# A change to a kernel

A Trainium2 kernel in Tile. Each change is traced through the code before it is run; then its result is given, and at the end why.

## The inputs

From the reference program:

~~~python
D_MODEL = 1024
BATCH = 1
SEQ = 128
DEPTH = 1
DEC_BATCH = 1
DEC_SEQ = 1024
PAST_LEN = 128
GRID_W = 64
N_HEADS_A = 8
HEAD_K = 128
HEAD_V = 128
D_A = N_HEADS_A * HEAD_V
N_GROUPS_B = 4
GROUP_B = 128
D_B = N_GROUPS_B * GROUP_B
CHUNK = 32
EPS = 1e-6
SPLITS = (D_A, 2 * D_A, 3 * D_A, 4 * D_A, 5 * D_A, 5 * D_A + D_B, 5 * D_A + 2 * D_B,
          5 * D_A + 2 * D_B + D_MODEL)
D_IN = 5 * D_A + 2 * D_B + 2 * D_MODEL
kernel_name = "hgrn2_fnet_gated_diffusion_step"
_drawn_inputs = setup_inputs
def setup_inputs(seed: int = 0) -> dict:
    key = jax.random.key(seed)
    ks = jax.random.split(key, 16)
    D = D_MODEL
    f32 = jnp.float32
    return {
        "x_prompt": jax.random.normal(ks[0], (BATCH, SEQ, D), f32),
        "x_sample": jax.random.normal(ks[1], (DEC_BATCH, DEC_SEQ, D), f32),
        "state_hgrn": 0.3 * jax.random.normal(ks[2], (DEC_BATCH, DEPTH, 2, N_HEADS_A, HEAD_K, HEAD_V), f32),
        "c": jax.random.normal(ks[3], (DEC_BATCH, D), f32),
        "c_ctx": jax.random.normal(ks[4], (D,), f32),
        "norm_w": 1.0 + 0.01 * jax.random.normal(ks[5], (DEPTH, D), f32),
        "w_ada": 0.5 * D ** -0.5 * jax.random.normal(ks[6], (DEPTH, D, 3 * D), f32),
        "b_ada": 0.02 * jax.random.normal(ks[7], (DEPTH, 3 * D), f32),
        "w_in": D ** -0.5 * jax.random.normal(ks[8], (DEPTH, D, D_IN), f32),
        "lb_raw": 0.5 * jax.random.normal(ks[9], (DEPTH, 2, D_A), f32),
        "gnorm_w": 1.0 + 0.01 * jax.random.normal(ks[10], (DEPTH, D_A), f32),
        "w_pa": D_A ** -0.5 * jax.random.normal(ks[11], (DEPTH, D_A, D), f32),
        "w_pb": D_B ** -0.5 * jax.random.normal(ks[12], (DEPTH, D_B, D), f32),
        "w_o": D ** -0.5 * jax.random.normal(ks[13], (DEPTH, D, D), f32),
        "final_norm_w": 1.0 + 0.01 * jax.random.normal(ks[14], (D,), f32),
    }
def setup_inputs(seed=0):
    import zlib
    import numpy as np
    out = dict(_drawn_inputs(seed))
    spreads = {}
    factors = {'state_hgrn': 200.0, 'norm_w': 16.872, 'gnorm_w': 200.0, 'final_norm_w': 179.858}
    for name, (base, spread) in spreads.items():
        noise = np.random.default_rng([zlib.crc32(name.encode()), seed]).standard_normal(out[name].shape)
        drawn = base * np.exp(spread * noise) if base else spread * noise
        out[name] = __import__('jax').numpy.asarray(drawn.astype(out[name].dtype))
    for name, factor in factors.items():
        out[name] = (out[name] * factor).astype(out[name].dtype)
    return out
~~~

## The kernel

This version passes the check below. Parts that the changes do not touch are left out, as marked.

~~~python
from contextlib import ExitStack, contextmanager
from itertools import chain, cycle
import numpy as np
import concourse.bass as bass
import concourse.tile as tile
from concourse import mybir
from concourse._compat import with_exitstack
from concourse.masks import make_identity
F32 = mybir.dt.float32
F32R = mybir.dt.float32r
I32 = mybir.dt.int32
AF = mybir.ActivationFunctionType
ALU = mybir.AluOpType
PSUM = bass.MemoryType.PSUM
P = 128
D = 1024
KT = D // P
LC = 128
LS = 1024
T = LC + LS
NCH = T // P
TW = 384
NT = T // TW
NH = 8
NG = 4
DEPTH = 1
GRID_W = 64
ROWS = LS // GRID_W
EPS = 1e-6
LEVELS = (1, 2, 4, 8, 16)
LATE_V = (2, 3)
LATER = 60
AHEAD = 4
STEP = 6
LATE_GT = -10
POOL_ADD = (4, 4, 5)
DVE_MUL = ()
DVE_LO = (6,)
DVE_W = ()
DVE_2 = (4, 7)
SUMS = (0, 0, 0)
WARM2 = (0, 0, 0, 0, 1, 0)
WARM = (0, 0, 2, 1, 2, 2)
STARTUP = "X0 X1 X2 A0 E0 A1 A2 A3 S0 S1 M0 H0 J0 W0 Q0 R0 S2 M1 J1 I0 W1 H1 Q1 T0 R1 M2 H2 J2 W2 Q2 I1 R2 T1 M3 J3 I2 W3 H3 Q3 R3 T2 M4 H4 J4 I3 Q4 R4 T3 M5 H5 J5 I4 Q5 R5 T4 M6 H6 I5 J6 Q6 R6 T5 M7 H7 J7 Q7 I6 R7 T6 I7 T7"
EARLY = (1, 2, 4)
LATE = (8, 16)
GRAN = 8
PIECES = ((0, 640), (640, T))
PATTERN = ['VVVVVVVVEVVE', 'LVVELVVLEVVLVVLVVLFLFLFLF'] + 6 * ['LFEYLFYLFYELFLFLFLFLFL'] + ['LFYLFYLFYLFLFLFLFLFLF', 'YFYFYFF']
HW = T // 2
W0 = 1280
FA = 2 * T // GRAN
SW = HW // 2
H1W = 640
def view(ap, off, dims):
    return bass.AP(ap.tensor, ap.offset + off, [list(ap.ap[0])] + [list(d) for d in dims])
@with_exitstack
def diffusion_step(ctx: ExitStack, tc: tile.TileContext, xT, x_tok, w_pr, w_v, w_ada, w_ada_gt,
# ... lines 59 to 61 left out
    def pool(name, bufs, **kw):
        return tc.tile_pool(name=name, bufs=bufs, reuse_waits="tile", **kw)
    const = ctx.enter_context(pool("const", 1))
    dram = ctx.enter_context(tc.tile_pool(name="dram", bufs=1, space=bass.MemoryType.DRAM))
    banks = {}
    def open_psum(**bufs):
        stack = ExitStack()
        for tag, n in bufs.items():
            banks[tag] = stack.enter_context(pool("ps_" + tag, n, space=PSUM))
        return stack
    psum = open_psum(d=6, s=2)
    v_dr = dram.tile([NH, P, NCH, P], F32, name="v_dr")
    ya_dr = dram.tile([NH, P, T], F32, name="ya_dr")
    yb_dr = dram.tile([NG, P, T], F32, name="yb_dr")
    q_dr = dram.tile([NH, P, T], F32, name="q_dr")
    kk_dr = dram.tile([NH, P, 2, T], F32, name="kk_dr")
    qq_dr = dram.tile([NH, P, 2, T], F32, name="qq_dr")
    fa_dr = dram.tile([NH, P, 2 * T // GRAN + NCH * 32], F32, name="fa_dr")
    f_dr = dram.tile([NH, P, 2, T], F32, name="f_dr")
    gz_dr = dram.tile([NH, P, T], F32, name="gz_dr")
    u_dr = dram.tile([NG, P, T], F32, name="u_dr")
    yf_dr = dram.tile([NG, P, T], F32, name="yf_dr")
    pa_dr = dram.tile([KT, P, T], F32, name="pa_dr")
    pb_dr = dram.tile([KT, P, T], F32, name="pb_dr")
    gt_dr = dram.tile([2, D], F32, name="gt_dr")
    g_dr = dram.tile([2, KT, P, T], F32, name="g_dr")
    @contextmanager
    def later(n):
        p = tc.cur_priority
        tc.cur_priority = p + n
        yield
        tc.cur_priority = p + 1
    def dense_ps():
        return banks["d"].tile([P, 512], F32, tag="d", name="d_ps")
    def scan_ps(tag="s"):
        return banks[tag].tile([P, 512], F32, tag=tag, name=tag + "_ps")
    ident = const.tile([P, P], F32, name="ident")
    make_identity(nc, ident)
    ones = const.tile([P, P], F32, name="ones")
    nc.vector.memset(ones, 1.0)
    eps = const.tile([P, 1], F32, name="eps")
    nc.vector.memset(eps, EPS)
    small = const.tile([P, 64], F32, name="small")
# ... lines 105 to 107 left out
    pos = const.tile([P, 2 + 4 * (ROWS + GRID_W)], F32, name="pos")
# ... lines 109 to 112 left out
    m_i = const.tile([P, len(LEVELS), 32], I32, name="m_i")
    m_d = const.tile([P, 32], F32, name="m_d")
    lb = const.tile([P, 16], F32, name="lb")
    omlb = const.tile([P, 16], F32, name="omlb")
    lbw = const.tile([P, 4, 16], F32, name="lbw")
    mx, ex, sm, cs = (lbw[:, i, :] for i in range(4))
    nc.vector.tensor_copy(mx, lb_in)
    nc.vector.tensor_tensor(out=ex, in0=lb_in, in1=mx, op=ALU.subtract)
    nc.scalar.activation(ex, ex, AF.Exp)
    nc.vector.reciprocal(sm, ex)
    nc.vector.tensor_tensor(out=cs, in0=ex, in1=sm, op=ALU.mult)
    nc.vector.tensor_tensor(out=lb, in0=cs, in1=cs, op=ALU.subtract)
    nc.vector.tensor_scalar(out=omlb, in0=lb, scalar1=-1.0, scalar2=1.0, op0=ALU.mult, op1=ALU.add)
    sc = const.tile([P, KT, 2], F32, name="sc")
    nc.scalar.activation(sc, cv, AF.Sigmoid)
    nc.vector.tensor_tensor(out=sc, in0=sc, in1=cv, op=ALU.mult)
    b1 = const.tile([P, 8], F32, name="b1")
    nc.vector.tensor_scalar(out=b1, in0=b_col[:, 8:16], scalar1=1.0, scalar2=None, op0=ALU.add)
    std0 = const.tile([P, 1], F32, name="std0")
    nc.scalar.activation(std0, ex[:, 0:1], AF.Sqrt)
# ... lines 133 to 139 left out
    h1 = [[(ha if k < 4 else hb).tile([P, H1W], F32R, name=f"h1{p}{k}") for p in "hl"] for k in range(KT)]
    h2 = [[(b12 if k < 4 else hb).tile([P, HW], F32R, name=f"h2{p}{k}") for p in "hl"] for k in range(KT)]
    def h_at(k, a, b):
        x, o = (h1, 0) if b <= H1W else (h2, HW)
        return x[k][0][:, a - o:b - o], x[k][1][:, a - o:b - o]
    def load_w(src, n_kt, width, pool, raws=1, eng=nc.gpsimd, sfx="", bufs=None):
        raw = pool.tile([P, n_kt, width], F32, tag="wr", name="w_raw", bufs=raws)
        nc.sync.dma_start(raw, src)
        return split_w(raw, n_kt, width, pool, eng, sfx, bufs)
    def split_w(raw, n_kt, width, pool, eng=nc.gpsimd, sfx="", bufs=None):
        hi = pool.tile([P, n_kt, width], F32R, tag="wh" + sfx, name="w_hi", bufs=bufs)
        nc.scalar.copy(hi, raw)
        lo = pool.tile([P, n_kt, width], F32R, tag="wl" + sfx, name="w_lo", bufs=bufs)
        eng.tensor_tensor(out=lo, in0=raw, in1=hi.bitcast(F32), op=ALU.subtract)
        return hi, lo
    last_pe = []
    def queued(ins):
        if last_pe:
            tc.add_manual_dep(ins.ins, last_pe.pop().name,
                              mybir.DependencyInfo(mybir.DependencyClass.NoSync, mybir.DependencyReason.DATA),
                              reason="issue order")
        last_pe.append(ins.ins)
    def matmul(*args, **kw):
        queued(nc.tensor.matmul(*args, **kw))
    def transpose(*args, **kw):
        queued(nc.tensor.transpose(*args, **kw))
    def mm3(out, pairs, mm=nc.tensor.matmul, first=True, last=True):
        n = len(pairs)
        for i, (sh, sl_, mh, ml) in enumerate(pairs):
            mm(out, lhsT=sh, rhs=mh, start=first and i == 0, stop=False)
            mm(out, lhsT=sh, rhs=ml, start=False, stop=False)
            mm(out, lhsT=sl_, rhs=mh, start=False, stop=last and i == n - 1)
    with pool("st", 1, side="right") as st, pool("st2", 2, side="right") as st2:
        sc32 = st.tile([P, KT, 32], F32, name="sc32")
        nc.vector.memset(sc32, 0.0)
        nc.vector.tensor_copy(sc32[:, :, 0:2], sc)
        def gemv(out, wa, n):
            for k in range(KT):
                j = k % 4
                nc.tensor.matmul(out[32 * j:32 * j + 32, :n], lhsT=sc32[:, k, :], rhs=wa[:, k, :], start=k < 4, stop=k >= 4)
        xs = [st.tile([P, KT, TW], F32, name=f"xs{t}") for t in range(NT)]
        rstd = st.tile([P, T], F32, name="rstd")
        WAB = 4
        last_ada = []
        def load_ada(k):
            wa = st2.tile([P, KT, 2 * P], F32, tag="wa", name="wa", bufs=WAB)
            last_ada.append(nc.sync.dma_start(wa, w_ada[k]))
            return wa
        def statistics(t):
# ... lines 189 to 191 left out
            if mode == 0:
                ssum = st2.tile([P, TW], F32, name="ssum")
            for half in range(2):
                for k in range(4):
                    eng = nc.gpsimd if 4 * half + k >= POOL_ADD[t] else nc.vector
                    lat = xs[t][:, 4 * half + k, l0:].rearrange("p (r c) -> p r c", c=GRID_W)
                    if half == 0:
                        pe = prow[:, k, r0:r0 + nr].unsqueeze(2).broadcast_to([P, nr, GRID_W])
                    else:
                        pe = pcol[:, k, :].unsqueeze(1).broadcast_to([P, nr, GRID_W])
                    eng.tensor_tensor(out=lat, in0=lat, in1=pe, op=ALU.add)
                if half:
                    sq = vb.tile([P, KT, 2 * P], F32, tag=("wh", "wl", "wh")[t], name="sq2").rearrange("p k n -> p (k n)")
                    sq = sq[:, :4 * TW].rearrange("p (k t) -> p k t", t=TW)
                else:
                    sq = st2.tile([P, 4, TW], F32, name="sq", bufs=1)
                nc.scalar.activation(sq, xs[t][:, 4 * half:4 * half + 4, :], AF.Square)
                for _ in range(WARM2[2 * t + half]):
                    nc.tensor.matmul(warm[:, :TW], lhsT=ones, rhs=sq[:, 0, :], start=True, stop=True)
                if mode != 1:
                    nc.vector.tensor_tensor(out=sq[:, 0:2, :], in0=sq[:, 0:2, :], in1=sq[:, 2:4, :], op=ALU.add)
                if mode:
                    n = 4 if mode == 1 else 2
                    for c in range(3):
                        i = TW + 3 * half + c
                        for k in range(n):
                            nc.tensor.matmul(ms[:, i:i + 1], lhsT=sq[:, k, c * P:(c + 1) * P], rhs=ones[:, 0:1], start=k == 0, stop=k == n - 1)
                    continue
                if half:
# ... lines 221 to 224 left out
            rs = st2.tile([P, 3], F32, name="rs")
# ... lines 226 to 229 left out
            else:
                for c in range(3):
                    nc.tensor.matmul(ms[:, TW + c:TW + c + 1], lhsT=ssum[:, c * P:(c + 1) * P], rhs=ones[:, 0:1], start=True, stop=True)
                su = ms[:, TW:TW + 3]
            nc.scalar.activation(rs, su, AF.Sqrt, bias=eps, scale=1.0 / D)
            nc.vector.reciprocal(rs, rs)
            dg = st2.tile([P, 3, P], F32, name="dg", bufs=1)
            nc.vector.tensor_tensor(out=dg, in0=ident.unsqueeze(1).broadcast_to([P, 3, P]),
                                    in1=rs.unsqueeze(2).broadcast_to([P, 3, P]), op=ALU.mult)
            rb = ms[:, :TW]
            nc.tensor.matmul(rb, lhsT=ones, rhs=dg, start=True, stop=True)
            nc.scalar.copy(rstd[:, t * TW:(t + 1) * TW], rb)
        def modulation(k, wa):
            mod = scan_ps()
            gemv(mod, wa, 2 * P)
            md = st2.tile([P, 2 * P], F32, name="md", bufs=1)
            nc.scalar.copy(md, mod[:, :2 * P])
            mc = mod[:, 2 * P:]
            for i in range(2):
                nc.tensor.matmul(mc[:, 2 * i:2 * i + 2], lhsT=md[:, i * P:(i + 1) * P], rhs=sl[:, 0:2], start=True, stop=True)
            ab = st.tile([P, 4], F32, tag=f"ab{k}", name="ab")
            nc.vector.tensor_scalar(out=ab[:, 0:2], in0=mc[:, 0:2], scalar1=b1[:, k:k + 1], scalar2=nw_col[:, k:k + 1],
                                    op0=ALU.add, op1=ALU.mult)
            nc.vector.tensor_scalar(out=ab[:, 2:4], in0=mc[:, 2:4], scalar1=b_col[:, k:k + 1], scalar2=None,
                                    op0=ALU.add)
            return ab
        def load_x(t):
            for i, ks in enumerate((slice(0, 4), slice(4, KT))):
                nc.sync.dma_start(xs[t][:, ks], xT[:, t, ks])
                for _ in range(WARM[2 * t + i]):
                    nc.tensor.matmul(warm[:, :TW], lhsT=ones, rhs=xs[t][:, 4 * i, :], start=True, stop=True)
        def normalise(k, t, ab):
            o = t * TW
            xk = xs[t][:, k, :]
            if t == 2 and k not in DVE_2:
                hi, lo = h_at(k, o, T)
                (nc.vector if k in DVE_MUL else nc.gpsimd).tensor_tensor(out=xk, in0=xk, in1=rstd[:, o:], op=ALU.mult)
                nc.scalar.activation(xk, xk, AF.Identity, bias=ab[:, 3:4], scale=ab[:, 1:2])
                nc.scalar.copy(hi, xk)
                (nc.vector if k in DVE_LO else nc.gpsimd).tensor_tensor(out=lo, in0=xk, in1=hi.bitcast(F32), op=ALU.subtract)
                return
            pieces = (((0, 0, LC), (1, LC, TW)), ((1, TW, H1W), (1, HW, 2 * TW)), ((1, 2 * TW, T),))[t]
# ... lines 272 to 274 left out
            for g, a, b in pieces:
                hi, lo = h_at(k, a, b)
                nc.scalar.activation(hi, xk[:, a - o:b - o], AF.Identity, bias=ab[:, 2 + g:3 + g])
                nc.vector.scalar_tensor_tensor(out=lo, in0=xk[:, a - o:b - o], scalar=ab[:, 2 + g:3 + g],
                                               in1=hi.bitcast(F32), op0=ALU.add, op1=ALU.subtract)
        e_ps = {}
        def gate0(k, a, b):
            for i in range(2):
# ... lines 283 to 287 left out
                if k == KT - 1:
                    n = -(-(b - a) // SW)
                    w = (b - a) // n
                    for p in range(n):
                        go = va.tile([P, SW], F32, tag="vo", name="go", bufs=2)[:, :w]
# ... lines 293 to 295 left out
        e_raw = vb.tile([P, KT, 2 * P], F32, tag="wr", name="w_raw")
        e_hi, e_lo = (va.tile([P, KT, 2 * P], F32R, tag="w" + x, name="e_" + x) for x in "hl")
# ... lines 298 to 322 left out
        with later(LATER):
            for n in range(4):
                wa = st2.tile([P, KT, 2 * P], F32, tag="wa", name="wa", bufs=4)
                nc.sync.dma_start(wa, w_ada_gt[n])
                bg = st2.tile([P, TW], F32, tag="ssum", name="bg")[0:2, :2 * P]
# ... lines 328 to 330 left out
                md = st2.tile([P, 2 * P], F32, name="md", bufs=1)
# ... lines 332 to 336 left out
    def project_v(pr, chunks):
        raw = vb.tile([P, KT, 2 * P], F32, tag="wr", name="w_raw")
        nc.sync.dma_start(raw, w_v[pr])
        hi, lo = split_w(raw, KT, 2 * P, (vb, va)[pr % 2])
        for c in chunks:
            ps = dense_ps()[:, :2 * P]
            mm3(ps, [(*h_at(k, c * P, (c + 1) * P), hi[:, k, :], lo[:, k, :]) for k in range(KT)])
            vo = va.tile([P, SW], F32, tag="vo", name="vo", bufs=2)[:, :2 * P].rearrange("p (h v) -> p h v", h=2)
            nc.vector.tensor_copy(vo, ps)
            nc.sync.dma_start(v_dr[2 * pr:2 * pr + 2, :, c, :].rearrange("h p v -> p h v"), vo)
    tm = {}
    for w in (0, 3, 2, 1):
        tp = tstack.enter_context(pool(f"tp{w}", 1, side="right"))
        tm[w] = [[tp.tile([P, HW], F32R, name=f"t{w}{p}{k}") for p in "hl"] for k in range(4)]
    with pool("tg", 1, side="right") as tg:
        for pr in range(NH // 2):
            with tc.issue_after(last_ada[-1].ins):
                project_v(pr, range(5 if pr in LATE_V else 0, NCH))
            for k in ((0,1,2,3), (), (), ())[pr]:
                for j in range(2):
                    js = slice(j * SW, (j + 1) * SW)
                    r = tg.tile([P, 2, 2, SW], F32, name="r")
# ... lines 359 to 363 left out
                    ts = tg.tile([P, 4, SW], F32, name="ts")
# ... lines 365 to 373 left out
    banks_in_turn = cycle("doo")
    def any_ps():
        return scan_ps(next(banks_in_turn))
    lstack = ExitStack()
    lp = lstack.enter_context(pool("lp", 1))
    def load_head(p, hd, tags=("kk", "qq", "fa")):
        kk, qq = (p.tile([P, 2, T], F32, tag=t, name=t) for t in tags[:2])
        nc.sync.dma_start(kk, kk_dr[hd])
        nc.sync.dma_start(qq, qq_dr[hd])
        fa = p.tile([P, FA + NCH * 32], F32, tag=tags[2], name="fa")
        nc.sync.dma_start(fa, fa_dr[hd])
        return kk, qq, fa[:, :FA], fa[:, FA:].rearrange("p (c t) -> p c t", t=32)
    def flat(x):
        return x.rearrange("p d t -> p (d t)")
    def grow(ff, kk, qq, m, w=T, g=1):
        n, mg, wg = w // (2 * m), m // g, w // g
        dims = [[2 * m, n], [w + m, 2], [1, m]]
        for x, off, step in ((qq, wg + mg, -(wg + mg)), (kk, mg, wg - mg)):
            xv = view(x, 0, dims)
            nc.vector.tensor_tensor(out=xv, in0=xv, in1=view(ff, off, [[2 * mg, n], [step, 2], [0, m]]), op=ALU.mult)
        fv = [view(ff, o, [[wg, 2], [2 * mg, n]]) for o in (0, mg)]
        nc.vector.tensor_tensor(out=fv[0], in0=fv[0], in1=fv[1], op=ALU.mult)
    def halves(x, km, m, w=T):
        nc.scalar.copy(km.rearrange("p (b i m) -> p b i m", i=2, m=m), view(x, 0, [[2 * m, w // (2 * m)], [w + m, 2], [1, m]]))
    def merge(a32, m, ps, n):
        pv = ps[:, :n * 32].rearrange("p (c t) -> p c t", t=32)
        if m == 0:
            nc.vector.tensor_tensor(out=a32, in0=pv, in1=m_d.unsqueeze(1).broadcast_to([P, n, 32]), op=ALU.mult)
        else:
            nc.vector.copy_predicated(out=a32, mask=m_i[:, LEVELS.index(m), :].unsqueeze(1).broadcast_to([P, n, 32]), data=pv)
    def within(ps, km, qm, n, mm):
        for c in range(n):
            for j in range(4):
                ts = slice(c * P + 32 * j, c * P + 32 * j + 32)
                mm(ps[32 * j:32 * j + 32, c * 32:c * 32 + 32], lhsT=km[:, ts], rhs=qm[:, ts], start=True, stop=True)
    def fourier():
        cu = lp.tile([P, 2, W0], F32, tag="kk", name="cu")
# ... lines 411 to 416 left out
        def fps():
            return scan_ps()
        for g in range(NG):
            nc.sync.dma_start(u, u_dr[g])
            wk = flat(lp.tile([P, 2, W0], F32, tag="qq", name="wk"))
# ... lines 422 to 425 left out
            vc = fps()
            nc.tensor.matmul(vc[:, :2 * P], lhsT=u[:, :LC], rhs=cd, start=True, stop=True)
            nc.scalar.copy(vcs, vc[:, :2 * P])
            yc = fps()
            for i in range(2):
                nc.tensor.matmul(yc[:, :P], lhsT=vcs[:, i, :], rhs=xd[:, i, :], start=i == 0, stop=i == 1)
            nc.scalar.copy(yf[:, :LC], yc[:, :P])
            ul = u[:, LC:]
            nc.gpsimd.tensor_tensor(out=pm[:, 0, 1:512], in0=ul[:, 1:512], in1=view(u, LC + 1023, [[-1, 511]]), op=ALU.add)
            nc.gpsimd.tensor_tensor(out=pm[:, 1, 1:512], in0=ul[:, 1:512], in1=view(u, LC + 1023, [[-1, 511]]),
                                    op=ALU.subtract)
            nc.vector.tensor_copy(pm[:, 0, 0:513:512], ul[:, 0:513:512])
            for f, (i, op_) in enumerate(((0, ALU.add), (0, ALU.subtract), (1, ALU.subtract), (1, ALU.add))):
                nc.gpsimd.tensor_tensor(out=fo[:, f, i:256], in0=pm[:, i, i:256], in1=view(pm, i * 513 + 512 - i, [[-1, 256 - i]]),
                                        op=op_)
            nc.vector.memset(fo[:, 2, 0:1], 0.0)
            nc.vector.tensor_copy(fo[:, 3, 0:1], pm[:, 1, 256:257])
            yield
            for f in range(4):
                ps = fps()
                for i in range(2):
                    nc.tensor.matmul(ps[:, i * P:(i + 1) * P], lhsT=fo[:, f, i * P:(i + 1) * P], rhs=cd[:, f // 2, :],
                                     start=True, stop=True)
                nc.scalar.copy(fo[:, f], ps[:, :2 * P])
                if f % 2:
                    yield
            ps = fps()
            nc.tensor.matmul(ps[0:1, :P], lhsT=pm[:, 0, 256:257], rhs=cd[:, 0, :], start=True, stop=True)
            nc.scalar.copy(v256, ps[0:1, :P])
            vf = fo.rearrange("p f (i c) -> p f i c", i=2)
            os_ = pm[:, 1, :257]
            for odd in range(2):
                n = 256 if odd else 257
                for f in (2 + odd, odd):
                    tab = lp.tile([P, 2, 257], F32, name="tab")
                    nc.sync.dma_start(tab, seq_dft[:, f])
                    ps = fps()
                    for i in range(2):
                        nc.tensor.matmul(ps[:, :n], lhsT=vf[:, f, i, :], rhs=tab[:, i, :n], start=i == 0,
                                         stop=i == 1 and f != 0)
                    if f == 0:
                        nc.tensor.matmul(ps[:, :n], lhsT=v256, rhs=sr, start=False, stop=True)
                    if f > 1:
                        nc.scalar.copy(os_[:, :n], ps[:, :n])
                r0 = 0 if odd else 1
                nu = 256 if odd else 255
                nc.vector.tensor_tensor(out=view(yf, LC + odd, [[2, n]]), in0=ps[:, :n], in1=os_[:, :n], op=ALU.subtract)
                nc.vector.tensor_tensor(out=view(yf, LC + 1024 - 2 * r0 - odd, [[-2, nu]]), in0=ps[:, r0:r0 + nu],
                                        in1=os_[:, r0:r0 + nu], op=ALU.add)
                if odd:
                    nc.sync.dma_start(yf_dr[g], yf)
                yield
    def pieces():
        x = lp.tile([P, 2, W0], F32, tag="qq", name="px")
        z = lp.tile([P, 2, W0], F32, tag="kk", name="pz")
        sm_ = lp.tile([P, 2, 257], F32, tag="tab", name="ps").rearrange("p a b -> p (a b)")
        todo = [(hd, t0, t1) for hd in range(NH) for t0, t1 in PIECES]
        def load(hd, t0, t1):
            w = t1 - t0
            nc.sync.dma_start(x[:, 0, :2 * w].rearrange("p (d t) -> p d t", d=2), f_dr[hd, :, :, t0:t1])
            nc.sync.dma_start(z[:, 1, :w], q_dr[hd, :, t0:t1])
        load(*todo[0])
        for i, (hd, t0, t1) in enumerate(todo):
            w, n = t1 - t0, (t1 - t0) // P
            ff, qq, kk, q, k0 = x[:, 0, :2 * w], x[:, 1, :2 * w], z[:, 0, :2 * w], z[:, 1, :w], z[:, 1, w:2 * w]
            a32 = sm_[:, :n * 32].rearrange("p (c t) -> p c t", t=32)
            fa = sm_[:, n * 32:n * 32 + 2 * w // GRAN].rearrange("p (d t) -> p d t", d=2)
            for d in range(2):
                ds, es = slice(d * w, (d + 1) * w), slice((1 - d) * w, (2 - d) * w)
                nc.scalar.activation(kk[:, ds], ff[:, ds], AF.Identity, bias=ones[:, 0:1], scale=-1.0)
                nc.vector.tensor_tensor(out=qq[:, es], in0=q, in1=ff[:, ds], op=ALU.mult)
            nc.vector.tensor_tensor(out=k0, in0=kk[:, :w], in1=kk[:, w:], op=ALU.add)
            yield
            for m in (0,) + EARLY:
                if m:
                    halves(kk, k0, m, w)
                    halves(qq, q, m, w)
                    grow(ff, kk, qq, m, w)
                ps = scan_ps()
                within(ps, k0, q, n, nc.tensor.matmul)
                merge(a32, m, ps, n)
                if m == EARLY[-1]:
                    nc.scalar.copy(fa, ff.rearrange("p (d t) -> p d t", d=2)[:, :, 0:w:GRAN])
                    nc.sync.dma_start(kk_dr[hd, :, :, t0:t1], kk.rearrange("p (d t) -> p d t", d=2))
                    nc.sync.dma_start(qq_dr[hd, :, :, t0:t1], qq.rearrange("p (d t) -> p d t", d=2))
                    nc.sync.dma_start(fa_dr[hd, :, :FA].rearrange("p (d t) -> p d t", d=2)[:, :, t0 // GRAN:t1 // GRAN], fa)
                    nc.sync.dma_start(fa_dr[hd, :, FA + t0 // P * 32:FA + t1 // P * 32], sm_[:, :n * 32])
                    if i + 1 < len(todo):
                        load(*todo[i + 1])
                yield
    four = chain(fourier(), pieces())
    with pool("se", 1) as se, pool("sl", 1) as sl_, pool("sp", 1) as sp:
        def split(src, tag):
            p = sl_ if tag in ("a12", "a22", "s4") else sp
            hi, lo = (p.tile([P, 4, P], F32R, name=tag + x) for x in "hl")
            nc.scalar.copy(hi, src)
            eng = nc.vector if tag[0] == "s" else nc.gpsimd
            eng.tensor_tensor(out=lo, in0=src, in1=hi.bitcast(F32), op=ALU.subtract)
            return hi, lo
        def pair(n, evacs):
            raw = sp.tile([P, KT, 2 * P], F32, name="raw")
            for d in range(2):
                ks = slice(4 * d, 4 * d + 4)
                (nc.scalar if n == 1 else nc.sync).dma_start(raw[:, ks], w_pr[n][:, ks])
            sa = sp.tile([P, 4, P], F32, name="sa")
            (a11, a21), (a12, a22) = [[raw[:, 4 * d:4 * d + 4, i * P:(i + 1) * P] for i in range(2)] for d in range(2)]
            w = {1: split(a11, "a11")}
            nc.vector.tensor_tensor(out=sa, in0=a21, in1=a22, op=ALU.add)
            w[5] = split(sa, "s1")
            nc.vector.tensor_tensor(out=sa, in0=sa, in1=a11, op=ALU.subtract)
            w[6] = split(sa, "s2")
            nc.vector.tensor_tensor(out=a21, in0=a11, in1=a21, op=ALU.subtract)
            w[7] = split(a21, "s3")
            w[2] = split(a12, "a12")
            w[4] = split(a22, "a22")
            nc.vector.tensor_tensor(out=sa, in0=a12, in1=sa, op=ALU.subtract)
            w[3] = split(sa, "s4")
            mov = {1: h1[:4], 2: h1[4:], 3: h2[4:], 4: tm[3], 5: tm[0], 6: tm[1], 7: tm[2]}
            def add(out, x, m):
                nc.vector.tensor_tensor(out=out, in0=m, in1=x, op=ALU.add)
            for j in range(2):
                js = slice(j * SW, (j + 1) * SW)
                m = {}
                for i in (1, 5, 6, 7, 4, 2, 3):
                    m[i] = any_ps()[:, :SW]
                    mm3(m[i], [(w[i][0][:, k, :], w[i][1][:, k, :], mov[i][k][0][:, js], mov[i][k][1][:, js])
                               for k in range(4)])
                    if i in (() if n < 3 else (5, 4) if n < 8 else (5, 7, 2)):
                        next(four, None)
                m1, u1, u2, u3 = (se.tile([P, SW], F32, name=x) for x in ("m1", "u1", "u2", "u3"))
                ca, cb = (se.tile([P, 2, SW], F32, tag="c", name="c", bufs=3) for _ in range(2))
                nc.scalar.copy(m1, m[1])
                add(u1, m1, m[6])
                add(u2, u1, m[7])
                add(cb[:, 1], u2, m[5])
                add(u3, u1, m[5])
                add(ca[:, 0], m1, m[2])
                add(cb[:, 0], u2, m[4])
                add(ca[:, 1], u3, m[3])
                for c, (evac, dst) in zip((ca, cb), evacs):
                    evac(c, j)
                    nc.sync.dma_start(dst.rearrange("p (h j t) -> p h j t", h=2, j=2)[:, :, j, :], c)
        def plain(c, j):
            pass
        def sigmoid(c, j):
            nc.scalar.activation(c, c, AF.Sigmoid)
        def silu(c, j, gain=None):
            sg = se.tile([P, 2, SW], F32, name="sg")
            nc.scalar.activation(sg, c, AF.Sigmoid)
            if gain is None:
                nc.gpsimd.tensor_tensor(out=c, in0=c, in1=sg, op=ALU.mult)
            else:
                nc.vector.scalar_tensor_tensor(out=c, in0=c, scalar=gain, in1=sg, op0=ALU.mult, op1=ALU.mult)
        def forget(i):
            def ev(c, j):
                nc.scalar.activation(c, c, AF.Sigmoid)
                nc.scalar.activation(c, c, AF.Identity, bias=lb[:, i:i + 1], scale=omlb[:, i:i + 1])
            return ev
        def silu_gain(hd):
            return lambda c, j: silu(c, j, gn_col[:, hd:hd + 1])
        def silu_fourier(g):
            yf = yfs[g // 2][:, g % 2]
            nc.sync.dma_start(yf, yf_dr[g])
            def ev(c, j):
                silu(c, j)
                nc.gpsimd.tensor_tensor(out=c, in0=c, in1=yf.rearrange("p (h j t) -> p h j t", h=2, j=2)[:, :, j, :],
                                        op=ALU.mult)
            return ev
        n = 1
        for g in range(0, NG, 2):
            pair(n, ((plain, u_dr[g]), (plain, u_dr[g + 1])))
            n += 1
        for hd in range(NH):
            pair(n, ((silu, q_dr[hd]), (forget(hd), f_dr[hd, :, 0, :])))
            pair(n + 1, ((forget(8 + hd), f_dr[hd, :, 1, :]), (silu_gain(hd), gz_dr[hd])))
            n += 2
        for j in range(1, KT):
            pair(n, ((sigmoid, g_dr[0, j]), (sigmoid, g_dr[1, j])))
            n += 1
        for _ in four:
            pass
        yfs = [lp.tile([P, 2, T], F32, tag=t, name="yfs") for t in ("kk", "qq")]
        for g in range(0, NG, 2):
            pair(n, ((silu_fourier(g), yb_dr[g]), (silu_fourier(g + 1), yb_dr[g + 1])))
            n += 1
        first = load_head(lp, 0, ("kk", "qq", "tab"))
        tstack.close()
        pw = hstack.enter_context(pool("pw", 1, side="right"))
        def split_v(raws):
            w = []
            for i, raw in enumerate(raws):
                hi, lo = (pw.tile([P, 2, 2 * P], F32R, name=f"v{x}{i}") for x in "hl")
                nc.scalar.copy(hi, raw)
                (nc.vector if i % 2 else nc.gpsimd).tensor_tensor(out=lo, in0=raw, in1=hi.bitcast(F32), op=ALU.subtract)
                w += [(hi[:, k, :], lo[:, k, :]) for k in range(2)]
            return w
        raw = sp.tile([P, KT, 2 * P], F32, name="raw")
# ... lines 623 to 625 left out
    sc_pools = ExitStack()
    s2 = sc_pools.enter_context(pool("s2", 1))
    s0 = [sc_pools.enter_context(pool(f"s0{i}", 1)) for i in range(2)]
    s1 = sc_pools.enter_context(pool("s1", 1))
    yc_stack = ExitStack()
    yc = yc_stack.enter_context(pool("yc", 1))
    heads = {}
    def scan_blocks(hd, kk, qq, fa, a32):
        kk2, qq2 = flat(kk), flat(qq)
        for m in LATE:
            ps = scan_ps()
            km = s0[0].tile([P, T], F32, name="km", bufs=2)
            halves(kk2, km, m)
            qm = s0[0].tile([P, T], F32, name="qm", bufs=1)
            halves(qq2, qm, m)
            grow(fa, kk2, qq2, m, g=GRAN)
            within(ps, km, qm, NCH, matmul)
            merge(a32, m, ps, NCH)
            if m == LATE[-1]:
                heads[hd] = (fa, kk, qq, a32)
            yield
    def scan_rest(hd):
        fa, kk, qq, a32 = heads.pop(hd)
        kk2, qq2 = flat(kk), flat(qq)
        vt = s1.tile([P, T], F32, name="vt").rearrange("p (c v) -> p c v", v=P)
        nc.sync.dma_start(vt, v_dr[hd])
        S = s1.tile([P, 2, KT, P], F32, name="S")
        nc.sync.dma_start(S[:, 0, 0, :], state[0, hd])
        nc.sync.dma_start(S[:, 1, KT - 1, :], state[1, hd])
        att = s1.tile([P, NCH, P], F32, name="att")
        ps = scan_ps("o")
        for c in range(NCH):
            for j in range(4):
                t0, t1 = c * P + 32 * j, c * P + 32 * (j ^ 1)
                matmul(ps[32 * j:32 * j + 32, c * 32:c * 32 + 32], lhsT=kk[:, j % 2, t0:t0 + 32],
                       rhs=qq[:, 1 - j % 2, t1:t1 + 32], start=True, stop=True)
        for j in range(4):
            r = slice(32 * j, 32 * j + 32)
            nc.scalar.copy(att[r, :, r], a32[r])
            o = 32 * (j ^ 1)
            nc.scalar.copy(att[r, :, o:o + 32], ps[r, :NCH * 32].rearrange("p (c t) -> p c t", t=32))
        grow(fa, kk2, qq2, 32, g=GRAN)
        yield
        for c0, c1 in ((0, 5), (5, 9)):
            ps = scan_ps("o")
# ... lines 671 to 679 left out
        grow(fa, kk2, qq2, 64, g=GRAN)
        tot = s1.tile([P, 2, NCH], F32, name="tot")
        nc.vector.tensor_copy(tot, fa.rearrange("p (d t) -> p d t", d=2)[:, :, 0:T // GRAN:P // GRAN])
        yield
        ns = s2.tile([P, TW], F32, tag="gz", name="ns", bufs=3)[:, :2 * P].rearrange("p (d v) -> p d v", d=2)
# ... lines 685 to 688 left out
        for b in range(0, len(jobs), 4):
# ... lines 690 to 692 left out
            kts.append(s2.tile([P, HW], F32, name="kt_sb", bufs=4)[:, :4 * P].rearrange("p (c t) -> p c t", c=4))
# ... lines 694 to 712 left out
        ss = s1.tile([P, NCH], F32, name="ss", bufs=2)
        ons = []
        for g in range(3):
# ... lines 716 to 722 left out
            sq = s1.tile([P, P], F32, name="sq")
# ... lines 724 to 728 left out
            on = s2.tile([P, HW], F32, tag="kt_sb", name="on", bufs=4)[:, :TW].rearrange("p (c t) -> p c t", c=3)
# ... lines 730 to 733 left out
        for g in range(3):
            gz = s2.tile([P, TW], F32, name="gz", bufs=3)
# ... lines 736 to 749 left out
    def new_y(k, h):
        return [yps[h].tile([P, HW], F32R, tag=f"y{x}{k}", name=f"y{x}{k}") for x in "hl"]
    def load_y(src, k, h, eng=nc.gpsimd):
        hi, lo = new_y(k, h)
        if y_raw:
            yr = y_raw.pop(0)
        else:
            yr = yrp.tile([P, HW], F32, name="yr", bufs=2)
            nc.sync.dma_start(yr, src[:, h * HW:(h + 1) * HW])
        nc.scalar.copy(hi, yr)
        eng.tensor_tensor(out=lo, in0=yr, in1=hi.bitcast(F32), op=ALU.subtract)
        return hi, lo
    def branch(i, j, h, ys, w, mm=matmul, new_ps=dense_ps):
        for t in range(2):
            ts, a = slice(t * SW, (t + 1) * SW), h * HW + t * SW
            gs = (gx[t] if gx else y2).tile([P, SW], F32, name="gs", bufs=3)
# ... lines 766 to 774 left out
            yield
    def load_pab(j, k0):
        return load_w(w_pab[j, :, k0:k0 + 4, :], 4, P, y2, raws=2)
    def late_v():
        for n, pr in enumerate(LATE_V):
# ... lines 780 to 783 left out
            raws = [s2.tile([P, HW], F32, tag="kt_sb", name="raw", bufs=4) for i in range(4)]
# ... lines 785 to 792 left out
            for c in range(5):
# ... lines 794 to 798 left out
                vo = s2.tile([P, TW], F32, tag="gz", name="vo", bufs=3)[:, :2 * P].rearrange("p (h v) -> p h v", h=2)
# ... lines 800 to 802 left out
    def dense():
        nonlocal merged, y2, yrp
        for _ in late:
# ... lines 806 to 808 left out
        merged = mp.tile([P, KT, T], F32, name="merged")
# ... lines 810 to 812 left out
        for i, k0, src in ((1, KT, yb_dr), (0, 0, ya_dr)):
# ... lines 814 to 826 left out
    done = rest = iter(())
# ... lines 828 to 832 left out
        done, rest = rest, scan_rest(n - 1) if 0 < n <= NH else iter(())
# ... lines 834 to 837 left out
    for _ in fill:
# ... lines 839 to 844 left out
    fw = op.tile([P, D], F32, name="fw")
    pc = op.tile([P, 512], F32, name="pc")
    wo = []
    def load_wo(k):
        wr = op.tile([P, D], F32, name="wr")
        nc.sync.dma_start(wr, w_o[k])
        hi, lo = (op.tile([P, D], F32R, name=f"w{x}{k}") for x in "hl")
        nc.scalar.copy(hi, wr)
        nc.vector.tensor_tensor(out=lo, in0=wr, in1=hi.bitcast(F32), op=ALU.subtract)
        wo.append((hi, lo))
# ... lines 855 to 858 left out
    def ahead(n, split):
        if n < len(steps):
            if split:
                ws.append(split_w(raws.pop(0), 4, P, y2, nc.vector))
            else:
                raws.append(y2.tile([P, 4, P], F32, tag="wr", name="w_raw"))
                nc.sync.dma_start(raws[-1], w_pab[steps[n][0], :, 4:8, :])
# ... lines 866 to 883 left out
    for c in range(NCH):
        cs_ = slice(c * P, (c + 1) * P)
        mh = o2.tile([P, KT, P], F32R, name="mh")
        ml = o2.tile([P, KT, P], F32R, name="ml")
# ... lines 888 to 891 left out
        if c < 2:
            gt = op.tile([P, D], F32, name="gt")
            with tc.issue_after(last_gs[LATE_GT].ins):
                nc.sync.dma_start(gt, gt_dr[c].partition_broadcast(P))
        xr = op.tile([P, D], F32, name="xr")
        with tc.issue_after(last_gs[LATE_GT].ins):
            nc.sync.dma_start(xr, x_tok[cs_, :])
        if c:
            pr_ = o2.tile([P, 512], F32, name="pr_", bufs=1)
# ... lines 901 to 905 left out
        xo = o2.tile([P, D], F32, name="xo")
        s_ = o2.tile([P, 6], F32, name="s_")
        last = c == NCH - 1
# ... lines 909 to 932 left out
    def emb(n):
        a = np.arange(n, dtype=f)[:, None] * freqs[None, :]
        return np.concatenate([np.sin(a), np.cos(a)], axis=-1).astype(f)
    row, col = emb(ROWS), emb(GRID_W)
    def chan(e):
        return np.ascontiguousarray(e.T.reshape(4, P, -1).transpose(1, 0, 2))
# ... lines 939 to 942 left out
    def trig(fn, n, num):
        return fn(2 * np.pi * (np.asarray(n) % num) / num)
# ... lines 945 to 960 left out
def _layout(x_prompt, x_sample, state_hgrn, c, c_ctx, norm_w, w_ada, b_ada, w_in, lb_raw, gnorm_w, w_pa, w_pb, w_o,
            final_norm_w):
    x = np.concatenate([x_prompt[0], x_sample[0]], 0)
    def col(v):
        return v.reshape(-1, P).T
    def blocks(w, width=P):
        kt, n = w.shape[0] // P, w.shape[1] // width
        return w.reshape(kt, P, n, width).transpose(2, 1, 0, 3)
    w = w_in[0]
    A, B = D, D // 2
# ... lines 971 to 983 left out
    sh, scl = blocks(ada[:, :D]), blocks(ada[:, D:2 * D])
# ... lines 985 to 992 left out
def kernel(**inputs):
# ... lines 994 to 998 left out
    args = {k: nc.dram_tensor(f"in_{k}", a.shape, mybir.dt.from_np(a.dtype), kind="ExternalInput").ap()
            for k, a in arrays.items()}
    args["y"] = nc.dram_tensor("out_y", (T, D), F32, kind="ExternalOutput").ap()
    args["new_state"] = nc.dram_tensor("out_state", (NH, 2, P, P), F32, kind="ExternalOutput").ap()
# ... lines 1003 to 1009 left out
~~~

## The check

Each version is built for the chip and then run in the instruction-level simulator with its race detector on. The run must end, and the outputs must be finite and agree with the reference within bounds. A version can fail by a data race, a semaphore race, a deadlock, NaN or inf, wrong values, a read of memory that it has not written, or a refusal by the build. The simulator fills memory that was never written with NaN and refuses most reads of bytes that still belong to an earlier tile. Tile gives a tile its slot at its first write; tiles of one tag take their slots in the order in which the code first writes them, while other ready work may be reordered; a deadlock over slots is found when the kernel is built.

## Change 1, to the kernel above

~~~diff
--- before.py
+++ after.py
@@ -42,6 +42,7 @@
 WARM2 = (0, 0, 0, 0, 1, 0)
 WARM = (0, 0, 2, 1, 2, 2)
 STARTUP = "X0 X1 X2 A0 E0 A1 A2 A3 S0 S1 M0 H0 J0 W0 Q0 R0 S2 M1 J1 I0 W1 H1 Q1 T0 R1 M2 H2 J2 W2 Q2 I1 R2 T1 M3 J3 I2 W3 H3 Q3 R3 T2 M4 H4 J4 I3 Q4 R4 T3 M5 H5 J5 I4 Q5 R5 T4 M6 H6 I5 J6 Q6 R6 T5 M7 H7 J7 Q7 I6 R7 T6 I7 T7"
+PRODUCTS = (1, 5, 6, 2, 7, 4, 3)
 EARLY = (1, 2, 4)
 LATE = (8, 16)
 GRAN = 8
@@ -163,12 +164,12 @@
         queued(nc.tensor.matmul(*args, **kw))
     def transpose(*args, **kw):
         queued(nc.tensor.transpose(*args, **kw))
-    def mm3(out, pairs, mm=nc.tensor.matmul, first=True, last=True):
+    def mm3(out, pairs, mm=nc.tensor.matmul, first=True, last=True, **kw):
         n = len(pairs)
         for i, (sh, sl_, mh, ml) in enumerate(pairs):
-            mm(out, lhsT=sh, rhs=mh, start=first and i == 0, stop=False)
-            mm(out, lhsT=sh, rhs=ml, start=False, stop=False)
-            mm(out, lhsT=sl_, rhs=mh, start=False, stop=last and i == n - 1)
+            mm(out, lhsT=sh, rhs=mh, start=first and i == 0, stop=False, **kw)
+            mm(out, lhsT=sh, rhs=ml, start=False, stop=False, **kw)
+            mm(out, lhsT=sl_, rhs=mh, start=False, stop=last and i == n - 1, **kw)
     with pool("st", 1, side="right") as st, pool("st2", 2, side="right") as st2:
         sc32 = st.tile([P, KT, 32], F32, name="sc32")
         nc.vector.memset(sc32, 0.0)
@@ -480,11 +481,13 @@
         z = lp.tile([P, 2, W0], F32, tag="kk", name="pz")
         sm_ = lp.tile([P, 2, 257], F32, tag="tab", name="ps").rearrange("p a b -> p (a b)")
         todo = [(hd, t0, t1) for hd in range(NH) for t0, t1 in PIECES]
-        def load(hd, t0, t1):
+        def load_f(hd, t0, t1):
             w = t1 - t0
             nc.sync.dma_start(x[:, 0, :2 * w].rearrange("p (d t) -> p d t", d=2), f_dr[hd, :, :, t0:t1])
-            nc.sync.dma_start(z[:, 1, :w], q_dr[hd, :, t0:t1])
-        load(*todo[0])
+        def load_q(hd, t0, t1):
+            nc.sync.dma_start(z[:, 1, :t1 - t0], q_dr[hd, :, t0:t1])
+        load_f(*todo[0])
+        load_q(*todo[0])
         for i, (hd, t0, t1) in enumerate(todo):
             w, n = t1 - t0, (t1 - t0) // P
             ff, qq, kk, q, k0 = x[:, 0, :2 * w], x[:, 1, :2 * w], z[:, 0, :2 * w], z[:, 1, :w], z[:, 1, w:2 * w]
@@ -496,30 +499,32 @@
                 nc.vector.tensor_tensor(out=qq[:, es], in0=q, in1=ff[:, ds], op=ALU.mult)
             nc.vector.tensor_tensor(out=k0, in0=kk[:, :w], in1=kk[:, w:], op=ALU.add)
             yield
-            for m in (0,) + EARLY:
-                if m:
-                    halves(kk, k0, m, w)
-                    halves(qq, q, m, w)
-                    grow(ff, kk, qq, m, w)
+            for m, m2 in zip((0,) + EARLY, EARLY + (0,)):
                 ps = scan_ps()
                 within(ps, k0, q, n, nc.tensor.matmul)
                 merge(a32, m, ps, n)
-                if m == EARLY[-1]:
-                    nc.scalar.copy(fa, ff.rearrange("p (d t) -> p d t", d=2)[:, :, 0:w:GRAN])
-                    nc.sync.dma_start(kk_dr[hd, :, :, t0:t1], kk.rearrange("p (d t) -> p d t", d=2))
-                    nc.sync.dma_start(qq_dr[hd, :, :, t0:t1], qq.rearrange("p (d t) -> p d t", d=2))
-                    nc.sync.dma_start(fa_dr[hd, :, :FA].rearrange("p (d t) -> p d t", d=2)[:, :, t0 // GRAN:t1 // GRAN], fa)
+                if m2:
+                    halves(kk, k0, m2, w)
+                    halves(qq, q, m2, w)
+                    grow(ff, kk, qq, m2, w)
+                    if m2 == EARLY[-1]:
+                        nc.scalar.copy(fa, ff.rearrange("p (d t) -> p d t", d=2)[:, :, 0:w:GRAN])
+                        if i + 1 < len(todo):
+                            load_f(*todo[i + 1])
+                        nc.sync.dma_start(kk_dr[hd, :, :, t0:t1], kk.rearrange("p (d t) -> p d t", d=2))
+                        nc.sync.dma_start(qq_dr[hd, :, :, t0:t1], qq.rearrange("p (d t) -> p d t", d=2))
+                        nc.sync.dma_start(fa_dr[hd, :, :FA].rearrange("p (d t) -> p d t", d=2)[:, :, t0 // GRAN:t1 // GRAN], fa)
+                    yield
+                else:
+                    if i + 1 < len(todo):
+                        load_q(*todo[i + 1])
                     nc.sync.dma_start(fa_dr[hd, :, FA + t0 // P * 32:FA + t1 // P * 32], sm_[:, :n * 32])
-                    if i + 1 < len(todo):
-                        load(*todo[i + 1])
-                yield
+        yield
     four = chain(fourier(), pieces())
     with pool("se", 1) as se, pool("sl", 1) as sl_, pool("sp", 1) as sp:
-        def split(src, tag):
-            p = sl_ if tag in ("a12", "a22", "s4") else sp
-            hi, lo = (p.tile([P, 4, P], F32R, name=tag + x) for x in "hl")
+        def split(src, eng):
+            hi, lo = (sl_.tile([P, 4, P], F32R, tag=x, name="w" + x, bufs=5) for x in "hl")
             nc.scalar.copy(hi, src)
-            eng = nc.vector if tag[0] == "s" else nc.gpsimd
             eng.tensor_tensor(out=lo, in0=src, in1=hi.bitcast(F32), op=ALU.subtract)
             return hi, lo
         def pair(n, evacs):
@@ -527,44 +532,55 @@
             for d in range(2):
                 ks = slice(4 * d, 4 * d + 4)
                 (nc.scalar if n == 1 else nc.sync).dma_start(raw[:, ks], w_pr[n][:, ks])
-            sa = sp.tile([P, 4, P], F32, name="sa")
+            s1, s2 = (sp.tile([P, 4, P], F32, name=x) for x in ("s1", "s2"))
             (a11, a21), (a12, a22) = [[raw[:, 4 * d:4 * d + 4, i * P:(i + 1) * P] for i in range(2)] for d in range(2)]
-            w = {1: split(a11, "a11")}
-            nc.vector.tensor_tensor(out=sa, in0=a21, in1=a22, op=ALU.add)
-            w[5] = split(sa, "s1")
-            nc.vector.tensor_tensor(out=sa, in0=sa, in1=a11, op=ALU.subtract)
-            w[6] = split(sa, "s2")
-            nc.vector.tensor_tensor(out=a21, in0=a11, in1=a21, op=ALU.subtract)
-            w[7] = split(a21, "s3")
-            w[2] = split(a12, "a12")
-            w[4] = split(a22, "a22")
-            nc.vector.tensor_tensor(out=sa, in0=a12, in1=sa, op=ALU.subtract)
-            w[3] = split(sa, "s4")
+            def weights(i):
+                if i in (1, 2, 4):
+                    return split({1: a11, 2: a12, 4: a22}[i], nc.gpsimd)
+                out, x, y, op = {5: (s1, a21, a22, ALU.add), 6: (s2, s1, a11, ALU.subtract),
+                                 7: (a21, a11, a21, ALU.subtract), 3: (s2, a12, s2, ALU.subtract)}[i]
+                nc.vector.tensor_tensor(out=out, in0=x, in1=y, op=op)
+                return split(out, nc.vector)
             mov = {1: h1[:4], 2: h1[4:], 3: h2[4:], 4: tm[3], 5: tm[0], 6: tm[1], 7: tm[2]}
-            def add(out, x, m):
-                nc.vector.tensor_tensor(out=out, in0=m, in1=x, op=ALU.add)
-            for j in range(2):
-                js = slice(j * SW, (j + 1) * SW)
-                m = {}
-                for i in (1, 5, 6, 7, 4, 2, 3):
-                    m[i] = any_ps()[:, :SW]
-                    mm3(m[i], [(w[i][0][:, k, :], w[i][1][:, k, :], mov[i][k][0][:, js], mov[i][k][1][:, js])
-                               for k in range(4)])
-                    if i in (() if n < 3 else (5, 4) if n < 8 else (5, 7, 2)):
-                        next(four, None)
-                m1, u1, u2, u3 = (se.tile([P, SW], F32, name=x) for x in ("m1", "u1", "u2", "u3"))
-                ca, cb = (se.tile([P, 2, SW], F32, tag="c", name="c", bufs=3) for _ in range(2))
-                nc.scalar.copy(m1, m[1])
-                add(u1, m1, m[6])
-                add(u2, u1, m[7])
-                add(cb[:, 1], u2, m[5])
-                add(u3, u1, m[5])
-                add(ca[:, 0], m1, m[2])
-                add(cb[:, 0], u2, m[4])
-                add(ca[:, 1], u3, m[3])
-                for c, (evac, dst) in zip((ca, cb), evacs):
-                    evac(c, j)
-                    nc.sync.dma_start(dst.rearrange("p (h j t) -> p h j t", h=2, j=2)[:, :, j, :], c)
+            w = {i: weights(i) for i in PRODUCTS}
+            ps, x, cs = {}, {}, {}
+            def keep(i, j):
+                x[i, j] = se.tile([P, SW], F32, tag=f"x{i}", name=f"x{i}", bufs=2)
+                nc.scalar.copy(x[i, j], ps["a", j])
+            def result(b, h, j, i, bank):
+                if (b, j) not in cs:
+                    cs[b, j] = se.tile([P, 2, SW], F32, tag="c", name="c", bufs=4)
+                c = cs[b, j]
+                if i is None:
+                    nc.scalar.copy(c[:, h], ps[bank, j])
+                else:
+                    nc.vector.tensor_tensor(out=c[:, h], in0=ps[bank, j], in1=x[i, j], op=ALU.add)
+            def done(b, j):
+                evac, dst = evacs[b]
+                evac(cs[b, j], j)
+                nc.sync.dma_start(dst.rearrange("p (h j t) -> p h j t", h=2, j=2)[:, :, j, :], cs[b, j])
+            for i in PRODUCTS:
+                bank = {5: "d", 3: "d", 2: "b"}.get(i, "a")
+                for j in range(2):
+                    js = slice(j * SW, (j + 1) * SW)
+                    if i in (1, 5, 2):
+                        ps[bank, j] = any_ps()[:, :SW]
+                    mm3(ps[bank, j], [(w[i][0][:, k, :], w[i][1][:, k, :], mov[i][k][0][:, js], mov[i][k][1][:, js])
+                                      for k in range(4)], first=i in (1, 5, 2), skip_group_check=True)
+                    if i in (1, 6, 7):
+                        keep(i, j)
+                    if i == 2:
+                        result(0, 0, j, 1, "b")
+                    elif i == 7:
+                        result(1, 1, j, 7, "d")
+                    elif i == 4:
+                        result(1, 0, j, None, "a")
+                        done(1, j)
+                    elif i == 3:
+                        result(0, 1, j, 6, "d")
+                        done(0, j)
+                if i in (() if n < 3 else (5, 6, 2, 7, 3) if n < 7 else (5, 2, 7, 3)):
+                    next(four, None)
         def plain(c, j):
             pass
         def sigmoid(c, j):
~~~

### Trace

1. The hunks, in order.
   - `PRODUCTS = (1, 5, 6, 2, 7, 4, 3)`: the new product order.
   - `mm3(..., **kw)`: forwards keywords to every matmul.
   - `pieces`: `load` becomes `load_f` (x row 0) and `load_q` (z row 1). The level loop becomes pairs (m, m2), with `load_f` moved ahead of the last products and the yields moved.
   - `split`: all weights use tags "h" and "l" in `sl_`, 5 slots each.
   - `pair`: new tiles s1 and s2; `weights`; PSUM accumulation in banks a, d and b for two j; tags x1, x6, x7 (2 slots each) and c (4 slots); new `next(four)` places.

2. Are the sums the same? The old code gives ca0 = m1+m2, ca1 = m1+m6+m5+m3, cb0 = m1+m6+m7+m4, cb1 = m1+m6+m7+m5. The new order runs as follows.
   - 1: a = m1, x1 = m1. 5: d = m5. 6: a = m1+m6, x6 = a.
   - 2: b = m2, `result(0, 0, j, 1, "b")` = m2+m1.
   - 7: a = m1+m6+m7, x7 = a, `result(1, 1, j, 7, "d")` = m5+x7.
   - 4: a gains m4, and `result(1, 0, j, None, "a")` copies it.
   - 3: d = m5+m3, `result(0, 1, j, 6, "d")` = d+x6.
   
   All four match. The d read at product 7 is traced before product 3 adds to it.

3. Are the weights the same? s1 = a21+a22, s2 = s1-a11, a21 = a11-a21, s2 = a12-s2, as with the old `sa`. Product 5 reads a21 before 7 overwrites it. The first s2 is split for 6 before 3 rewrites it. Raw a22 and a12 stay intact. Equal.

4. Does accumulation survive across products? `first=i in (1, 5, 2)` starts a, d and b; 6, 7, 4 and 3 issue only `start=False`. The Trainium skill (PSUM) states that a matmul without the first flag adds where the bit is set, that a starting matmul clears the bits of its own 2 KiB bank, and that ScalarE and VectorE accesses leave the bits alone. Each `any_ps()` tile is [P, 512] fp32 = 2048 bytes, one whole bank, so d's start cannot clear a's bits. The output is columns 0..287 on 128 partitions every time, so every added element has its bit set. `stop=True` on each product leaves the bits set; a reopened group is what `skip_group_check=True` is for, and the keyword goes to `nc.tensor.matmul`. The `keep` copy between two products is a read followed by a write of one tile, which Tile orders. No fault.

5. Are there enough PSUM slots? Six `any_ps()` calls per pair with `cycle("doo")` give a0=d, a1=o, d0=o, d1=d, b0=o, b1=o; six is a multiple of three, so each pair starts in phase. At most two d and four o are live. The line that reopens these pools is left out. With three o slots b1 could still take b0's, since b0 is read at once by `result`. Only two o slots or one d slot would stick. The printed cycle asks o for twice as much as d, and 2+4+2 (with the initial s=2) fills eight banks. Nothing printed shows a shortage.

6. Do five weight slots deadlock? The seven splits are traced before any matmul. Tag h is first written in order 1,5,6,2,7,4,3. The sixth (weight 4) needs weight 1 released, by product 1 for j=0 and 1, which needs only weight 1 and its two banks. The seventh needs weight 5 released by product 5. Neither product needs weight 4 or 3, so matmuls run while those copies stand back. The next pair's first weight follows product 6. `raw`, s1 and s2 of the next pair follow splits of this one. No cycle.

7. Do c and x slots circulate? c is written as (0,0), (0,1) at product 2 and (1,0), (1,1) at 7: four slots. Stores at 4 and 3 release them, and the next pair needs one only at its product 2. x6 lives from 6 to 3 with one slot per j. x1 ends at 2, x7 at 7. Closed.

8. Space: a [P,4,P] fp32 tile is 2048 bytes. Old sl+sp: 6×2048 + 8×2048 + 8192 + 2048 = 38912. New: 10×2048 + 8192 + 4096 = 32768. In se, old m1/u1/u2/u3 plus c: 4608+6912 = 11520; new: 6912+9216 = 16128. Net −1536 bytes.

9. Do the generators read DRAM before it is written? The printed `fourier` yields are 1+2+2 per g, 20 in all. Pairs n=3..6 advance five times each: 20. u_dr is written by n=1,2. Advance 21, at n=7, starts `pieces` and loads head 0, whose f and q were stored by n=3 and 4. Each piece now has 1+3 yields: the m=4 stage runs on into the next piece, and the final `yield` stands outside the piece loop. So `load_f` of piece p+1 falls on advance 24+4p, the last of pair n=7+p, and `load_q` one later. Head h's first piece is p+1=2h, loaded in pair 6+2h; its f and q are complete at pair 4+2h. For h=7: pair 20 against 18. Additional unseen yields would only delay the loads. Total 85 advances against 20+19×4 = 96 by n=25, and `for _ in four` drains any rest before `yfs`.

10. Does moved `load_f` clobber something? It writes x[:,0,:2w'] after `grow(..., 4)` and the `fa` copy, the last readers of ff. The m=4 products read only k0 and q in z. The pending kk and qq stores read z row 0 and x row 1. `load_q` follows the last `within`; for w 512 to 640 it covers columns 512..639 of old k0, already read in program order and tracked. a32 and fa share sm_ (160+160 of 514 columns for w=640), with the a32 store after the last merge. Level order is unchanged: products m=0, then halves/grow 1, products 1, and so on. Closed.

11. Operands: `result` takes one PSUM input and one SBUF input on VectorE; GpSimd splits read SBUF only, as the Trainium skill demands (GpSimd cannot touch PSUM). Local `s1`, `s2`, `done`, `cs` and `ps` in `pair` shadow outer names only inside it.

12. Weighing: no certain fault appears. The riskiest access is product 6, 7 or 4 adding into bank a after a ScalarE read; `first=i in (1, 5, 2)` with one bank per tile closes it. The residual doubt is the unseen size of the o pool. The forecast is a pass.

Verdict before the run: it passes the check (chance of passing: 83 in 100).

### Result

The version passed the check. It also gave the right result on a Trainium2 chip.

## Why change 1 passed

A near version was refused by the build:

~~~text
AssertionError: tensor_tensor free size mismatch: AP[0] has 1 elements per partition, AP[1] has 288 elements per partition
  line 1014, in kernel: diffusion_step(tc, **args)
  line 606, in diffusion_step: pair(n, ((plain, u_dr[g]), (plain, u_dr[g + 1])))
  line 569, in pair: result(1, 1, j, 7, "d")
  line 551, in result: nc.vector.tensor_tensor(out=c[:, h], in0=ps[bank, j], in1=x[i, j], op=ALU.add)
~~~

From that version to this one (the hunks that bear on the fault; 5 others are left out):

~~~diff
--- before.py
+++ after.py
@@ -538,12 +544,12 @@
             mov = {1: h1[:4], 2: h1[4:], 3: h2[4:], 4: tm[3], 5: tm[0], 6: tm[1], 7: tm[2]}
             w = {i: weights(i) for i in PRODUCTS}
-            ps, x = {}, {}
+            ps, x, cs = {}, {}, {}
             def keep(i, j):
                 x[i, j] = se.tile([P, SW], F32, tag=f"x{i}", name=f"x{i}", bufs=2)
                 nc.scalar.copy(x[i, j], ps["a", j])
             def result(b, h, j, i, bank):
-                if (b, j) not in x:
-                    x[b, j] = se.tile([P, 2, SW], F32, tag="c", name="c", bufs=4)
-                c = x[b, j]
+                if (b, j) not in cs:
+                    cs[b, j] = se.tile([P, 2, SW], F32, tag="c", name="c", bufs=4)
+                c = cs[b, j]
                 if i is None:
                     nc.scalar.copy(c[:, h], ps[bank, j])
@@ -552,6 +558,6 @@
             def done(b, j):
                 evac, dst = evacs[b]
-                evac(x[b, j], j)
-                nc.sync.dma_start(dst.rearrange("p (h j t) -> p h j t", h=2, j=2)[:, :, j, :], x[b, j])
+                evac(cs[b, j], j)
+                nc.sync.dma_start(dst.rearrange("p (h j t) -> p h j t", h=2, j=2)[:, :, j, :], cs[b, j])
             for i in PRODUCTS:
                 bank = {5: "d", 3: "d", 2: "b"}.get(i, "a")
~~~

The place where the rewrite could most easily break is the bookkeeping of `pair`. `keep(i, j)` files SBUF copies under product numbers 1, 6 and 7. `result(b, h, j, i, bank)` files output tiles under `b`, which is 0 or 1. Both keys are (small integer, j), and 1 occurs in both sets.

Here `ps, x, cs = {}, {}, {}` and `if (b, j) not in cs` keep them apart.

The near version tested `(b, j) not in x`. Product 1 had stored x[1, 0] as a [P, SW] tile. At product 7, `result(1, 1, j, 7, "d")` found that key, allocated no c tile and took x1 as output. `c[:, h]` with h = 1 was then one column, against SW = 288 from PSUM: the message's 1 and 288. Product 2 had passed, because (0, 0) was not a key. The pair with `plain, u_dr[g]` in the traceback is the first kind built.

The rule is the builder's, from the message: operands must have equal free sizes. The colliding key comes from the code.

The values hold since each `any_ps()` tile fills one 2 KiB bank and only products 1, 5 and 2 start groups there. The Trainium skill's PSUM page has a matmul without the first flag add where the bit is set.

The trace in hindsight. The forecast was right. No step that the pass rests on is false. Recounted: 20 + 65 = 85 advances against 96 available, −1536 bytes, and 20 against 18 for head 7.

Steps 2, 4 and 9 carry the pass. Step 7 treats c and x as separate tiles without testing the dictionary keys, and step 11 names `cs` only for shadowing, so the risk that broke the near version was not closed.

Step 5 rested on the unprinted o pool; the pass settles that it suffices. Its remark that one d slot would stick does not follow: nothing up to the copy of a0 at product 4 for j=0 needs d1, so a0's slot can be freed first; this was not run. Step 4's account of `skip_group_check=True` was a guess. The pass shows that it is accepted; whether it is needed is not shown by the printed runs.

To carry over. When a rewrite stores tiles of different shapes in dictionaries keyed by small integers, list every key that each helper writes and tests, and check that no two helpers sharing a dictionary meet on a key.
